# A change to a kernel

A Trainium2 kernel in Tile. Each change is traced through the code before it is run; then its result is given, and at the end why.

## The inputs

From the reference program:

~~~python
D_MODEL = 1024
BATCH = 1
SEQ = 512
DEPTH = 2
CHUNK = 64
N_MIXERS = 2
N_SB_LAYERS = (DEPTH + 1) // 2
N_TM_LAYERS = DEPTH // 2
SB_HEADS = 16
SB_HEAD_DIM = D_MODEL // SB_HEADS
SB_QBLOCK = 128
TM_CHUNK = 128
TM_GROUPS = 8
TM_GROUP_DIM = D_MODEL // TM_GROUPS
D_FF = -(-8 * D_MODEL // (3 * 256)) * 256
EPS = 1e-6
kernel_name = "hybrid_stickbreak_tokenmlp_swiglu"
_drawn_inputs = setup_inputs
def setup_inputs(seed: int = 0) -> dict:
    key = jax.random.key(seed)
    ks = jax.random.split(key, 24)
    D = D_MODEL
    def nrm(k, shape, s):
        return jax.random.normal(k, shape, jnp.float32) * s
    return {
        "x": nrm(ks[0], (BATCH, SEQ, D), 1.0),
        "c": nrm(ks[1], (BATCH, D), 1.0),
        "mix_ada_w": nrm(ks[2], (DEPTH, D, 3 * D), 0.5 * D ** -0.5),
        "mix_ada_b": nrm(ks[3], (DEPTH, 3 * D), 0.02),
        "mix_pre_g": 1.0 + nrm(ks[4], (DEPTH, D), 0.02),
        "mix_post_g": 1.0 + nrm(ks[5], (DEPTH, D), 0.02),
        "sb_w_qkv": nrm(ks[6], (N_SB_LAYERS, D, 3 * D), D ** -0.5),
        "sb_w_o": nrm(ks[7], (N_SB_LAYERS, D, D), D ** -0.5),
        "tm_w_in": nrm(ks[8], (N_TM_LAYERS, D, 2 * D), D ** -0.5),
        "tm_ln_g": 1.0 + nrm(ks[9], (N_TM_LAYERS, D), 0.02),
        "tm_w_s": nrm(ks[10], (N_TM_LAYERS, TM_GROUPS, TM_CHUNK, TM_CHUNK), TM_CHUNK ** -0.5),
        "tm_b_s": 1.0 + nrm(ks[11], (N_TM_LAYERS, TM_GROUPS, TM_CHUNK), 0.02),
        "tm_w_out": nrm(ks[12], (N_TM_LAYERS, D, D), D ** -0.5),
        "ffn_ada_w": nrm(ks[13], (DEPTH, D, 3 * D), 0.5 * D ** -0.5),
        "ffn_ada_b": nrm(ks[14], (DEPTH, 3 * D), 0.02),
        "ffn_pre_g": 1.0 + nrm(ks[15], (DEPTH, D), 0.02),
        "ffn_post_g": 1.0 + nrm(ks[16], (DEPTH, D), 0.02),
        "ffn_w_gate": nrm(ks[17], (DEPTH, D, D_FF), D ** -0.5),
        "ffn_w_up": nrm(ks[18], (DEPTH, D, D_FF), D ** -0.5),
        "ffn_w_down": nrm(ks[19], (DEPTH, D_FF, D), D_FF ** -0.5),
    }
def setup_inputs(seed=0):
    import zlib
    import numpy as np
    out = dict(_drawn_inputs(seed))
    spreads = {}
    factors = {'mix_pre_g': 5.84,
     'mix_post_g': 6.536,
     'tm_ln_g': 59.49,
     'tm_b_s': 52.241,
     'ffn_pre_g': 5.039,
     'ffn_post_g': 22.288}
    for name, (base, spread) in spreads.items():
        noise = np.random.default_rng([zlib.crc32(name.encode()), seed]).standard_normal(out[name].shape)
        drawn = base * np.exp(spread * noise) if base else spread * noise
        out[name] = __import__('jax').numpy.asarray(drawn.astype(out[name].dtype))
    for name, factor in factors.items():
        out[name] = (out[name] * factor).astype(out[name].dtype)
    return out
~~~

## The kernel

This version passes the check below. Parts that the changes do not touch are left out, as marked.

~~~python
from contextlib import ExitStack
import numpy as np
import concourse.bass as bass
import concourse.tile as tile
from concourse import mybir
from concourse._compat import with_exitstack
F32 = mybir.dt.float32
F32R = mybir.dt.float32r
AF = mybir.ActivationFunctionType
ALU = mybir.AluOpType
P = 128
T = 512
NT = T // P
D = 1024
KD = D // P
DFF = 2816
KF = DFF // P
NPAIR = 8
EPS = 1e-6
NF = KF // 2
PAIRS = (tuple(range(NF)), (2, 4, 0, 6, 7, 1, 9, 10, 3, 5, 8))
SEVEN = ((2, 4, 6, 7, 9), (2, 4, 6, 7, 9, 10))
NLAST = 3
@with_exitstack
def trunk(ctx: ExitStack, tc: tile.TileContext, A: dict, out: bass.AP):
    nc = tc.nc
    consts = ctx.enter_context(tc.tile_pool(name="consts", bufs=1))
    wraw = ctx.enter_context(tc.tile_pool(name="wraw", bufs=2))
    wpool = ctx.enter_context(tc.tile_pool(name="wpool", bufs=5))
    adas = ctx.enter_context(tc.tile_pool(name="adas", bufs=1))
    npool = ctx.enter_context(tc.tile_pool(name="npool", bufs=2))
    small = ctx.enter_context(tc.tile_pool(name="small", bufs=4))
    s4 = ctx.enter_context(tc.tile_pool(name="s4", bufs=28))
    dram = ctx.enter_context(tc.tile_pool(name="dram", bufs=1, space=bass.MemoryType.DRAM))
    psum = ctx.enter_context(tc.tile_pool(name="psum", bufs=1, space=bass.MemoryType.PSUM))
# ... lines 36 to 38 left out
    def nm(s):
        uid[0] += 1
        return f"{s}_{uid[0]}"
    def slot(dt, name, a=2, b=512):
        return s4.tile([P, a, b], dt, tag="s4", name=nm(name))
    def bank(name, tag="b"):
        return psum.tile([P, 512], F32, tag=tag, bufs=6 if tag == "b" else 2, name=nm(name))
# ... lines 46 to 49 left out
        def __getattr__(self, op):
            def call(*args, **kw):
                b = getattr(nc.vector, op)(*args, **kw)
                if self.chain and self.prev is not None:
                    order(b, self.prev)
                self.prev = b
                return b
            return call
    dve = Vector()
    def pe_op(b):
        if pe["chain"] and pe["prev"] is not None:
            order(b, pe["prev"])
        pe["prev"] = b
    def order(b, before):
        tc.add_manual_dep(
            b.ins, before.ins.name,
            mybir.DependencyInfo(mybir.DependencyClass.NoSync, mybir.DependencyReason.DATA),
            reason="order",
        )
    def mm(o, l, r, start, stop, after=None):
        b = nc.tensor.matmul(o, l, r, start=start, stop=stop, skip_group_check=True)
        pe_op(b)
        if after is not None:
            order(b, after)
    last_tp = [None]
    def transpose(o, i):
        last_tp[0] = nc.tensor.transpose(o, i, ident)
        pe_op(last_tp[0])
    def mm3(o, lh, ll, rh, rl, start, stop):
        mm(o, lh, rh, start, False)
        mm(o, lh, rl, False, False)
        mm(o, ll, rh, False, stop)
    def load(dst, src):
        nc.sync.dma_start(out=dst, in_=src)
    def split(hi, lo, src, hi_dve=False):
        if hi_dve:
            dve.tensor_copy(hi, src)
        else:
            act.activation(hi, src, AF.Copy)
        dve.tensor_tensor(lo, src, hi.bitcast(F32), ALU.subtract)
# ... lines 90 to 96 left out
    def wload():
        src, a, b, key = stream[len(raws)]
        if src is None:
            raws.append(block_loads(key[1]))
            return
        raw = wraw.tile([P, a, b], F32, tag="raw", name=nm("raw"))
        load(raw[:], src)
        raws.append(raw)
    def wemit():
# ... lines 106 to 114 left out
        raw = raws[n]
# ... lines 116 to 119 left out
        if key[0] == "wqk" and key[1]:
            act.activation(h[:], raw[:], AF.Copy)
            nc.vector.tensor_tensor(l[:], raw[:], h[:].bitcast(F32), ALU.subtract)
            if len(raws) == n + 1 and stream[n + 1][3][0] == "wqk":
                wload()
        else:
            act.activation(h[:], raw[:], AF.Copy)
            last_low[0] = nc.vector.tensor_tensor(l[:], raw[:], h[:].bitcast(F32), ALU.subtract)
        got.append((h, l))
    def wtile(a, b):
        turn[0] = (turn[0] + 1) % sum(c for _, c in wpools)
        pool = wpools[0][0] if turn[0] < wpools[0][1] else wpools[1][0]
        return (
            pool.tile([P, a, b], F32R, tag="wh", name=nm("wh")),
            pool.tile([P, a, b], F32R, tag="wl", name=nm("wl")),
        )
    def block_loads(idx):
        x = wraw.tile([P, KD, P], F32, tag="raw", name=nm("rawx"))
        y = fwork["raw"].tile([P, KD, P], F32, tag="raw2", name=nm("rawy"))
        load(x[:], A["wx"][idx])
        load(y[:], A["wy"][idx])
        return x, y
    def blocks(xr, yr):
# ... lines 143 to 145 left out
        b21 = [fp.tile([P, 4, P], F32R, tag=f"b21{i}", name=nm("b21")) for i in range(2)]
        split(b21[0][:], b21[1][:], yr[:, 0:4, :])
        f13 = fp.tile([P, KD, P], F32, tag="f13", name=nm("f13"))
# ... lines 149 to 156 left out
        f24 = fp.tile([P, KD, P], F32, tag="f24", bufs=1, name=nm("f24"))
# ... lines 158 to 161 left out
        def half(t, i):
            return lambda k: (t[0][:, 4 * i + k, :], t[1][:, 4 * i + k, :])
        return {
            "B11": half(x, 0), "B22": half(x, 1), "B21": half(b21, 0),
            "T1": half(t13, 0), "T3": half(t13, 1), "T2": half(t24, 0), "T4": half(t24, 1),
        }
    def down_blocks(raw):
        h, l = wtile(4, 256)
        split(h[:, 0:3, :], l[:, 0:3, :], raw[:, 0:3, :])
        f = fwork["pool"].tile([P, 4, 256], F32, tag="f24", bufs=1, name=nm("f"))
# ... lines 172 to 178 left out
        W = {n: (h[:, i, :], l[:, i, :]) for i, n in enumerate(("B11", "B21", "B22"))}
# ... lines 180 to 182 left out
    def wget(src, look=3):
        n = taken[0]
        taken[0] += 1
        while len(got) < min(n + 1 + look, len(stream)):
            wemit()
        assert stream[n][3] == src, (stream[n][3], src)
        return got[n]
    def wadd(key, a, b, *idx):
        ap = A[key]
        stream.append((ap[idx], a, b, (key,) + idx))
    NH = 3
    NU = 5
# ... lines 195 to 228 left out
    st0 = tc.tile_pool(name="st0", bufs=1)
    stp = st0.__enter__()
    def ada0_raw(b, q):
        nk, n = (4, 256) if b < 2 else (2, 512)
        raw = stp.tile([P, nk, n], F32, tag="ra", bufs=8, name=nm("ada0"))
        load(raw[:], A["ada0s"][b, q] if b < 2 else A["ada0p"][b - 2, q])
        return raw
    cT = consts.tile([P, KD], F32, name="cT")
    load(cT[:], A["c"])
    x0, a0 = [], []
    for tt in range(NT):
# ... lines 240 to 242 left out
        if tt == 0:
            identt = consts.tile([P, P], F32, name="identt")
            load(identt[:], A["consts"][:, 0, :])
            cols = consts.tile([P, 4, KD], F32, name="cols")
            load(cols[:], A["cols"])
        elif tt == 3:
            a0.extend(ada0_raw(0, q) for q in range(2))
    wload()
# ... lines 251 to 253 left out
    ones_r = consts.tile([P, P], F32R, name="ones")[:]
    epsb = consts.tile([P, 1], F32, name="epsb")
    dve.memset(epsb[:], EPS)
    oneb = consts.tile([P, 2], F32, name="oneb")
# ... lines 258 to 260 left out
    sc = consts.tile([P, KD], F32, name="sc")
# ... lines 262 to 265 left out
    def ada_stt(acc, w, kk):
        dve.scalar_tensor_tensor(
            acc, w, sc[:, kk : kk + 1], acc, ALU.mult, ALU.add
        )
    ada = {}
    class Bg:
        def __init__(self, *parts, slots=0, lag=None, gap=2):
            self.slots = slots
            self.lag = slots if lag is None else lag
            self.gap = gap
            self.bank = lambda: bank("adaps", "p")
            self.parts = [
                (n, int(s), int(s) + (n != "G"), {"G": 2, "A": 1, "B": 0}[n]) for n, s in parts
            ]
            self.gen = self.run()
        def run(self):
            for name, at, s, part in self.parts:
# ... lines 283 to 287 left out
                for k in range(KD + self.lag):
                    if k < KD:
                        if self.slots:
                            raw = slot(F32, "rawada", 1, D)[:, 0, :]
                        else:
                            raw = fwork["raw"].tile([P, D], F32, tag="raw2", name=nm("rawada"))[:]
# ... lines 294 to 298 left out
            for name, at, s, part in self.parts:
                acc = ada[name, at]
                if part:
                    row = A["pre_g"] if part == 1 else A["post_g"]
                    g = slot(F32, "g", 1, D)[:, 0, :]
                    load(g, row[s : s + 1, :].to_broadcast([P, D]))
                for b in range(2):
                    c = slice(b * 512, (b + 1) * 512)
                    h = adas.tile([P, 512], F32R, tag="acch", name=nm("acch"))
                    l = adas.tile([P, 512], F32R, tag="accl", name=nm("accl"))
                    split(h[:], l[:], acc[:, c])
                    for _ in range(self.gap):
                        yield
                    ps = self.bank()
                    mm(ps[:], ones_r, h[:], True, False, last_tp[0])
                    mm(ps[:], ones_r, l[:], False, True)
                    if part == 0:
                        act.activation(acc[:, c], ps[:], AF.Copy)
                    elif part == 1:
                        dve.scalar_tensor_tensor(acc[:, c], ps[:], 1.0, g[:, c], ALU.add, ALU.mult)
                    else:
                        dve.tensor_tensor(acc[:, c], ps[:], g[:, c], ALU.mult)
        def step(self, n=1):
            while n and next(self.gen, self) is not self:
                n -= 1
            return n
    def rms(part, first=None):
        bias = epsb
        if first is not None:
            bias = small.tile([P, 1], F32, tag="ss", name=nm("ss"))
            dve.tensor_scalar(bias[:], first, 1.0 / D, EPS, ALU.mult, ALU.add)
        sd = small.tile([P, 1], F32, tag="sd", name=nm("sd"))
        last_sqrt[0] = act.activation(sd[:], part, AF.Sqrt, bias=bias[:], scale=1.0 / D)
        r = small.tile([P, 1], F32, tag="r", name=nm("r"))
        return sd, r
    def new_hT():
        return [
            (slot(F32R, "hTh"), slot(F32R, "hTl")) for _ in range(KD // 2)
        ]
    def hTk(hT, k, lo, n):
        h, l = hT[k // 2]
        return h[:, k % 2, lo : lo + n], l[:, k % 2, lo : lo + n]
    def hB(hT, k, lo, n):
        h, l = hT[lo // 256, k // 4]
        lo %= 256
        return h[:, k % 4, lo : lo + n], l[:, k % 4, lo : lo + n]
    def boundary(s, tt, y, xin, hT, S, tag):
        halves = [slice(0, 512), slice(512, D)]
        sq = [small.tile([P, 1], F32, tag=f"sq{hf}", name=nm("sq")) for hf in range(2)]
        t = npool.tile([P, D], F32, tag="n", name=nm("t"))
# ... lines 349 to 356 left out
        xd[tt] = dram.tile([P, D], F32, tag=f"x{tt}", bufs=2, name=nm("xd"))
        nc.gpsimd.dma_start(out=xd[tt][:], in_=x)
        sx = small.tile([P, 1], F32, tag="sx", name=nm("sx"))
# ... lines 360 to 365 left out
        for q in range(2):
            ps = bank("tp", tag)
            for k in range(4):
                kk = q * 4 + k
# ... lines 370 to 380 left out
            late.append(a)
        return lambda: sums(S, tt, late)
    def sums(S, tt, a):
        if S is None or tt < 2:
            return
        c = slice((tt - 2) * P, (tt - 1) * P)
# ... lines 387 to 389 left out
        f, g = [npool.tile([P, 2, 4, P], F32, tag="n", name=nm("fs")) for _ in range(2)]
        c0, c1 = [S["c", q][:, :, c] for q in range(2)]
        def part(n, f):
            split(S[n][0][:, :, c], S[n][1][:, :, c], f)
# ... lines 394 to 402 left out
    def x_load(tt):
        t = slot(F32, "x", 1, D)[:, 0, :]
        load(t, xd[tt][:] if tt in xd else A["x"][tt * P : (tt + 1) * P, :])
        return t
    def out_proj(s, nk, get_act, wkey, J, bg, hT, nxt=(), pre=None, S=None, steps=0, bg2=None):
        last = 0 if steps else 3
        mid = min(nk - J, -(-8 * len(bg.parts) // steps) + 1) if steps else None
        yp = None
        y = [[None, None] for _ in range(NT)]
        def step(k, tt, a, w, halves=(0, 1)):
            for hf in halves:
                if k == 0 or k == mid and tt == last:
                    y[tt][hf] = bank("y", "p" if tt == last else "b")
                mm3(
                    y[tt][hf][:],
                    a[0][:, tt * P : (tt + 1) * P], a[1][:, tt * P : (tt + 1) * P],
                    w[0][:, 0, hf * 512 : (hf + 1) * 512],
                    w[1][:, 0, hf * 512 : (hf + 1) * 512],
                    k == 0 or k == mid and tt == last, k == nk - 1 or k + 1 == mid and tt == last,
                )
        npre = 0
# ... lines 424 to 427 left out
        for k in range(nk - J):
            a = get_act(k)
            w = pre["w"][k] if k < npre else wget(wkey(k))
            for tt in range(NT):
                if k >= npre or tt not in pre["y"]:
                    step(k, tt, a, w)
            bg.step(steps)
            if bg2 is not None and mid is not None and k >= mid:
                bg2.step(1)
            if k + 1 == mid:
                yp = slot(F32, "yp")
                for hf in range(2):
                    act.activation(yp[:, hf, :], y[last][hf][:], AF.Copy)
                bg.step(99)
        bg.step(99)
        tail = [
            (k, get_act(k), wget(wkey(k), J + 1 if k == nk - J else 0))
            for k in range(nk - J, nk)
        ]
# ... lines 447 to 449 left out
        for tt in range(NT):
            for hf in range(2):
                for k, a, w in tail:
                    step(k, tt, a, w, (hf,))
            if tt == last and yp is not None:
                for hf in range(2):
                    dve.tensor_tensor(yp[:, hf, :], y[tt][hf][:], yp[:, hf, :], ALU.add)
                y[tt] = [yp[:, hf, :] for hf in range(2)]
            if tt < 2:
                boundary(s, tt, y[tt], xin, hT, S, "p" if last == 0 else "b")
                xs[tt + 2] = x_load(tt + 2)
        evacs, late = [], []
        for n, tt in enumerate((2, 3)):
            if nxt:
                evacs.append(nxt[n]())
            late.append(boundary(s, tt, y[tt], xin, hT, S, "p" if tt == 3 else "b"))
        if nxt:
            evacs.append(nxt[2]())
# ... lines 468 to 473 left out
    def sqrt_table():
        with tc.issue_after(last_act[0].ins):
            nc.scalar.preload_act_table_set("sqrt_and_others")
    bg0, bg = Bg("G0", slots=3, gap=1), Bg("A0", "B0", lag=1, gap=1)
    def ada_step(n=1):
        bg.step(bg0.step(n))
    add = consts.tile([P, KD, 2], F32, name="add")
    dve.tensor_copy(add[:, :, 1], cols[:, 1, :])
    dve.tensor_scalar(add[:, :, 0], cols[:, 0, :], 1.0, None, ALU.add)
    mul = consts.tile([P, KD, 2], F32, name="mul")
# ... lines 484 to 486 left out
    def norm0(tt):
        xt = x0[tt]
        junk = npool.tile([P, D], F32, tag="n", name=nm("junk"))
        sx = small.tile([P, 1], F32, tag="sx", name=nm("sx"))
        act.activation(junk[:], xt, AF.Square, accum_out=sx[:])
        sd, r1 = rms(sx[:])
        dve.reciprocal(r1[:], sd[:])
        dve.tensor_scalar(xt, xt, r1[:, 0:1], None, ALU.mult)
    def turn0(tt):
        xt = x0[tt]
        for q in range(2):
            ps = bank("tp0")
            for k in range(4):
                kk = q * 4 + k
                transpose(ps[:, k * P : (k + 1) * P], xt[:, kk * P : (kk + 1) * P])
            for k2 in range(2):
                dst = xhT[q * 2 + k2][:, :, tt * P : (tt + 1) * P]
                src = ps[:, k2 * 256 : (k2 + 1) * 256].rearrange("p (a b) -> p a b", a=2)
                if q and tt < 2:
                    dve.tensor_copy(dst, src)
                else:
                    act.activation(dst, src, AF.Copy)
    hT = new_hT()
    U = [[slot(F32R, "U", 4, 256) for _ in range(NT)] for _ in range(2)]
    def v_step(vb, hf, k, w):
        for tt in range(NT):
            a, b = hTk(hT, k, tt * P, P)
            mm3(vb[tt][:], a, b, w[0][:, k % 2, :], w[1][:, k % 2, :], k == 0, k == KD - 1)
    def v_evac(vb, tile2):
        vf = [tile2() for _ in range(2)]
        vf = [vf[tt // 2][:, tt % 2, :] for tt in range(NT)]
        for tt in range(NT):
            act.activation(vf[tt], vb[tt][:], AF.Copy)
        return vf
    TURNS = (2, 3, 0, 1)
    def shifted(vf, tt, vs):
        if tt == NT - 1:
            nc.gpsimd.memset(vs[96:P, :], 0.0)
        nc.gpsimd.dma_start(out=vs[0 : P - 1, :], in_=vf[tt][1:P, :])
        if tt < NT - 1:
            nc.gpsimd.dma_start(out=vs[P - 1 : P, :], in_=vf[tt + 1][0:1, :])
        return vs
    def u_step(vf, hf, tt, vs):
        b = dve.tensor_tensor(vs, vs, vf[tt], ALU.subtract)
        if not dve.chain:
            order(b, last_low[0])
        src = vs.rearrange("p (a e c) -> p a e c", a=4, e=2)
        dst = U[hf][tt][:].rearrange("p a (q c) -> p a q c", q=4)
        split(dst[:, :, 0::3, :], dst[:, :, 1:3, :], src)
    onec = oneb[:, 0:1]
    def ada0_sum(raws, n, nk, tag="acch"):
        acc = adas.tile([P, 512], F32, tag=tag, name=nm("acc"))
        nc.gpsimd.memset(acc[:, :n], 0.0)
        for q, raw in enumerate(raws):
            for k in range(nk):
                ada_stt(acc[:, :n], raw[:, k, :], q * nk + k)
        return acc
    def cols0(k):
        ps = bank("ab0", "p")
        mm(ps[:, 0:4], ident, add[:, k : k + 2, :].rearrange("p n a -> p (n a)"), True, False)
        return ps
    def sums0(ps, acc, k):
        for i in range(4):
            mm(ps[:, i : i + 1], acc[:, i * P : (i + 1) * P], onec, False, i == 3)
        ab = small.tile([P, 2, 2], F32, tag="ab", name=nm("ab"))
        dve.tensor_tensor(
            ab[:], ps[:, :4].rearrange("p (n a) -> p n a", a=2), mul[:, k : k + 2, :], ALU.mult
        )
        return ab
    def row0(raws):
        ps = bank("ab0", "p")
        for q, raw in enumerate(raws):
            for k in range(4):
                mm(ps[0:1, :256], sc[:, q * 4 + k : q * 4 + k + 1], raw[:, k, :], q + k == 0, q * 4 + k == 7)
        row = stp.tile([P, 256], F32, tag="row", bufs=2, name=nm("row"))
        dve.tensor_copy(row[0:1, :], ps[0:1, :256])
        ps = bank("ab0", "p")
        for i in range(2):
            mm(ps[:, i : i + 1], row[0:1, i * P : (i + 1) * P], oneb[0:1, 0:1], True, True)
        return ps
    def scales(ps, k):
        ab = small.tile([P, 2, 2], F32, tag="ab", name=nm("ab"))
        dve.tensor_tensor(ab[:, 0, :], ps[:, :2], add[:, k, :], ALU.add)
        dve.tensor_tensor(ab[:, 0, :], ab[:, 0, :], mul[:, k, :], ALU.mult)
        return ab
    def h0(ab, i, k):
        xk = xhT[k // 2][:, k % 2, :]
        act.activation(xk, xk, AF.Identity, scale=ab[:, i, 0:1], bias=ab[:, i, 1:2])
        h, l = hTk(hT, k, 0, T)
        split(h, l, xk)
    wv0, wqk0 = [], []
    def qk0_step(k):
        for w, pb in zip(wqk0, (pq0, pk0)):
            h, l = hTk(hT, k, 0, T)
            mm3(pb[:], w[0][:, k, :], w[1][:, k, :], h, l, k == 0, k == KD - 1)
# ... lines 582 to 594 left out
    wqk0.append(wget(("wqk", 0, 0), 0))
    vb = [bank("v0") for _ in range(NT)]
    pq0, pk0 = bank("pq"), bank("pk")
    v_step(vb, 0, 0, wv0[0])
    h0(scales(ab1, 1), 0, 1)
    wqk0.append(wget(("wqk", 0, 1), 0))
    wload()
    acc = ada0_sum(a2, 512, 2)
    for b in range(1, 4):
        ps = cols0(2 * b)
        if b > 1:
            v_step(vb, 0, 2 * b - 2, wv0[b - 1])
        qk0_step(2 * b - 2)
        an = [ada0_raw(b + 2, q) for q in range(4)] if b < 3 else []
        if b == 1:
            v_step(vb, 0, 1, wv0[0])
        ab = sums0(ps, acc, 2 * b)
        h0(ab, 0, 2 * b)
        wv0.append(wget(("wv", 0, b), 0))
        h0(ab, 1, 2 * b + 1)
        if b < 3:
            wload()
            acc = ada0_sum(an, 512, 2, ("acch", "accl")[b % 2])
        if b > 1:
            v_step(vb, 0, 2 * b - 1, wv0[b - 1])
        if b == 2:
            bg0.step(3)
        qk0_step(2 * b - 1)
        if b == 3:
            bg0.step(1)
    for k in (6, 7):
        v_step(vb, 0, k, wv0[3])
        bg0.step(1)
        qk0_step(k)
        bg0.step(1)
    cc = stp.tile([P, P], F32, name="cc")
    load(cc[:], A["consts"][:, 2, :])
    act.activation(ones_r, cc[:], AF.Copy)
    st0.__exit__(None, None, None)
    fwork["raw"] = ctx.enter_context(tc.tile_pool(name="wraw2", bufs=2))
    vf0 = v_evac(vb, lambda: slot(F32, "vf"))
    vs0 = [slot(F32, "vs") for _ in range(2)]
    vs0 = {tt: shifted(vf0, tt, vs0[tt // 2][:, tt % 2, :]) for tt in TURNS}
    o8 = []
    with tc.tile_pool(name="att", bufs=1) as att, tc.tile_pool(name="att2", bufs=2) as att2:
        qk = {}
        def evac_q(i, pq):
            q = slot(F32R, "q")
            act.activation(q[:, 0, :], pq[:], AF.Copy, scale=0.125)
            dve.scalar_tensor_tensor(
                q[:, 1, :], pq[:], 0.125, q[:, 0, :].bitcast(F32), ALU.mult, ALU.subtract
            )
            qk[i] = [q]
        def evac_k(i, pk):
            kt = slot(F32R, "k")
            split(kt[:, 0, :], kt[:, 1, :], pk[:])
            qk[i].append(kt)
        early = {"y": {3: [None, None], 2: [None, None]}, "w": []}
        def filler():
            for i in range(1, NPAIR):
                for e, evac in enumerate((evac_q, evac_k)):
                    pb = bank("pqk", "p")
                    w = wget(("wqk", i, e))
                    for k in range(KD):
                        h, l = hTk(hT, k, 0, T)
                        mm3(pb[:], w[0][:, k, :], w[1][:, k, :], h, l, k == 0, k == KD - 1)
                        if k == KD - 1:
                            evac(i, pb)
                        yield
            early["w"].extend(wget(("wo", k)) for k in range(NEARLY))
            for tt, y in early["y"].items():
                tok = slice(tt * P, (tt + 1) * P)
                for k, w in enumerate(early["w"]):
                    for hf in range(2):
                        if k == 0:
                            y[hf] = bank("y", "p" if tt == 3 else "b")
                        c = slice(hf * 512, (hf + 1) * 512)
                        mm3(
                            y[hf][:], o8[k][:, 0, tok], o8[k][:, 1, tok],
                            w[0][:, 0, c], w[1][:, 0, c], k == 0, False,
                        )
                        yield
        NEARLY = 4
        FIRST = (8, 9)
        FILLS = (2, 3, 2, 2, 2, 2, 3)
        LAST = (2, 2, 2, 2, 2, 1, 1), (1, 2, 1, 1, 1, 1, 1), (2, 0, 2, 0, 2, 2, 0)
        fgen = filler()
        def fill(n, at=None):
            for j in range(n):
                next(fgen, None)
                if at is not None and j in [min(a, n - 1) for a in at]:
                    ada_step()
        B31, B2, B0 = (3, 1), (2,), (0,)
        gaps = {}
        for js in (B31, B2, B0):
            at, n = {}, 0
            for h in range(2):
                for j in js:
                    at[h, j] = n
                    n += T - P * j + 1
            t = att.tile([P, -(-n // 16) * 16], F32, name=nm("ones"))[:, : n - 1]
            nc.gpsimd.memset(t, 0.0)
            for o in at.values():
                if o:
                    nc.gpsimd.memset(t[:, o - 1 : o], 1.0)
                load(t[:, o : o + P], A["consts"][:, 1, :])
            gaps[js] = t, at, n - 1
        g = att.tile([P, 1040], F32, name="ga")
        nc.gpsimd.memset(g[:], 0.0)
        left = {True: [att.tile([P, 1040], F32, name=nm("left")) for _ in range(3)],
                False: [att.tile([P, 528], F32, name=nm("left"))]}
        def attend(i):
            weights, fs = {}, []
            vhf = i // 4
            def layout(js):
                offs, N = {}, 0
                for j in js:
                    offs[j] = N
                    N += T - P * j
                return offs, N
            def scores(js):
                q, kt = qk[i]
                offs, N = layout(js)
                for j in js:
                    o, n = offs[j], T - P * j
                    js_ = slice(j * P, (j + 1) * P)
                    for t, (a, b) in enumerate(((0, 0), (0, 1), (1, 0))):
                        for h in range(2):
                            hr = slice(64 * h, 64 * h + 64)
                            mm(
                                zb[h][:, o : o + n], q[hr, a, js_], kt[hr, b, j * P : T],
                                j == js[0] and t == 0, t == 2,
                            )
                tri, at, M = gaps[js]
                free = left[js[0] != 2]
                r = free.pop(0)
                free.append(r)
                with tc.issue_after(table.ins):
                    for h in range(2):
                        for j in js:
                            o, n = at[h, j], T - P * j
                            last_act[0] = act.activation(
                                g[:, o : o + n], zb[h][:, offs[j] : offs[j] + n], AF.Sigmoid, scale=-1.0
                            )
                dve.tensor_tensor_scan(r[:, :M], g[:, :M], tri, 1.0, ALU.mult, ALU.max)
                for h in range(2):
                    for j in js:
                        weights[h, j] = r, at[h, j]
            turned = {}
            def flip(blocks, h):
                ps = tw[h]
                n = 0
                for jj, js in blocks:
                    for j in js:
                        r, o = weights[h, j]
                        o += (jj - j) * P
                        transpose(ps[:, n : n + P], r[:, o : o + P])
                        n += P
                ar = att2.tile([P, 2, T], F32R, tag="ar", name=nm("ar"))
                act.activation(ar[:, 0, :n], ps[:, :n], AF.Identity, bias=minus)
                dve.scalar_tensor_tensor(
                    ar[:, 1, :n], ps[:, :n], 1.0, ar[:, 0, :n].bitcast(F32),
                    ALU.subtract, ALU.subtract,
                )
                turned[blocks[0][0], h] = ar
            def values(blocks, h, stop):
                ar = turned[blocks[0][0], h]
                start = blocks is LATE
                n = 0
                for jj, js in blocks:
                    w = len(js) * P
                    for e in range(2):
                        mm(
                            av[h][:, js[0] * P : js[0] * P + w],
                            U[vhf][jj][:, i % 4, h * P : (h + 1) * P], ar[:, e, n : n + w],
                            start and n + e == 0, stop and jj == 3 and e == 1,
                        )
                    n += w
            def gather():
                f = slot(F32, "of", 1, 512)[:, 0, :]
                fs.append(f)
                for h in range(2):
                    main, cross = [slice(64 * e, 64 * e + 64) for e in (h, 1 - h)]
                    act.activation(f[main, :], av[h][cross, :], AF.Copy)
                for h in range(2):
                    main = slice(64 * h, 64 * h + 64)
                    dve.tensor_tensor(f[main, :], av[h][main, :], f[main, :], ALU.add)
            def part():
                o = slot(F32R, "o")
                o8.append(o)
                split(o[:, 0, :], o[:, 1, :], fs[0])
            return scores, flip, values, gather, part
        with tc.issue_after(last_sqrt[0].ins):
            table = nc.scalar.preload_act_table_set("sigmoid_and_others")
        pe["chain"] = True
        evac_q(0, pq0)
        evac_k(0, pk0)
        LATE = ((2, (2,)), (3, (2, 3)))
        EARLY = ((0, (0,)), (1, (0, 1))), ((2, (0, 1)), (3, (0, 1)))
        vb = [bank("v1") for _ in range(NT)]
        zb = [bank("z") for _ in range(2)]
        bg0.bank = bg.bank = lambda: zb[0]
        cur = attend(0)
        for k in range(KD):
            if k % 2 == 0:
                wv = wget(("wv", 1, k // 2))
            v_step(vb, 1, k, wv)
            if k in (3, 5):
                cur[0](B31 if k == 3 else B2)
            if k in (1, 2, 6):
                ada_step()
            if k > 3:
                tt = TURNS[k - 4]
                u_step(vf0, 0, tt, vs0[tt])
        vf1 = v_evac(vb, lambda: npool.tile([P, 2, 512], F32, tag="n", name=nm("vf")))
        def shifted1(n):
            vs = att.tile([P, 512], F32, tag="vs", name=nm("vs"))
            return shifted(vf1, TURNS[n], vs[:])
        vs1 = shifted1(0)
        dve.chain = True
        tw = [bank("tw") for _ in range(2)]
        av = [bank("av") for _ in range(2)]
        fill(3, (1,))
        cur[0](B0)
        for n in FIRST:
            fill(n, (0, 2, 4, 6))
        for i in range(NPAIR):
            scores, flip, values, gather, part = cur
            more = i + 1 < NPAIR
            F = iter(FILLS if i < 5 else LAST[i - 5])
            flip(LATE, 0)
            flip(LATE, 1)
            if i:
                last_part()
            fill(next(F))
            if more:
                cur = attend(i + 1)
                cur[0](B31)
            fill(next(F), (1,))
            values(LATE, 0, False)
            values(LATE, 1, False)
            fill(next(F))
            flip(EARLY[0], 0)
            flip(EARLY[0], 1)
            if i < 4:
                u_step(vf1, 1, TURNS[i], vs1)
                vs1 = shifted1(i + 1) if i < 3 else None
            fill(next(F))
            if more:
                cur[0](B2)
            fill(next(F), (1,))
            values(EARLY[0], 0, False)
            values(EARLY[0], 1, False)
            flip(EARLY[1], 0)
            flip(EARLY[1], 1)
            fill(next(F))
            if more:
                cur[0](B0)
            fill(next(F), (1,) if i > 3 else ())
            values(EARLY[1], 0, True)
            values(EARLY[1], 1, True)
            gather()
            last_part = part
        last_part()
        for _ in fgen:
            pass
        ada_step(99)
        pe["chain"] = dve.chain = False
    wpool2 = ctx.enter_context(tc.tile_pool(name="wpool2", bufs=1))
    wpools.append((wpool2, 1))
    def act_split(src):
        t = slot(F32R, "as")
        split(t[:, 0, :], t[:, 1, :], src)
        return t[:, 0, :], t[:, 1, :]
    jpool = ctx.enter_context(tc.tile_pool(name="jpool", bufs=1))
    junk = jpool.tile([P, D], F32, name="junk")
    fpool = ctx.enter_context(tc.tile_pool(name="fpool", bufs=2))
    fwork["pool"] = fpool
    class Ffn:
        def __init__(self, s, li, hT, S):
            self.s, self.li, self.hT, self.S = s, li, hT, S
            self.act = []
            self.ws = {}
        def w(self, f, look):
            if f not in self.ws:
                self.ws[f] = [wget(("wgu", self.li, f, e), look) for e in range(2)]
            return self.ws[f]
        def unit(self, f, lo, n, look=3):
            w = self.w(f, look)
            g = bank("gu")
            gp, up = g[:, :n], g[:, n:]
            for pb, ww in ((gp, w[0]), (up, w[1])):
                for k in range(KD):
                    h, l = hB(self.hT, k, lo, n)
                    mm3(pb, ww[0][:, k, :], ww[1][:, k, :], h, l, k == 0, k == KD - 1)
            def evac():
                if f // 2 == len(self.act):
                    self.act.append(slot(F32, "act"))
                st = fpool.tile([P, 768], F32, tag="e", name=nm("silu"))
                last_act[0] = act.activation(st[:, :n], gp, AF.Silu)
                dve.tensor_tensor(
                    self.act[f // 2][:, f % 2, lo : lo + n], st[:, :n], up, ALU.mult
                )
            return evac
        def first(self):
            return [lambda f=f: self.unit(f, 0, 256, 2) for f in range(NH)]
        def seven(self, f):
            W = wget(("blocks", (self.li, f - NH)), 1)
            R1, R2, R3 = [bank(n)[:, :256] for n in ("r1", "r2", "r3")]
            S = {n: (lambda k, t=self.S[n]: (t[0][:, k, :], t[1][:, k, :])) for n in "1234"}
            S["A11"] = lambda k: hB(self.hT, k, 0, 256)
            S["A12"] = lambda k: hB(self.hT, k + 4, 0, 256)
            S["A22"] = lambda k: hB(self.hT, k + 4, 256, 256)
            def product(o, a, b, start, stop):
                for k in range(4):
                    h, l = S[a](k)
                    wh, wl = W[b](k)
                    mm3(o, wh, wl, h, l, start and k == 0, stop and k == 3)
            e = fpool.tile([P, 3, 256], F32, tag="e", name=nm("e"))
            gu = npool.tile([P, 2, T], F32, tag="n", name=nm("gu"))
            lo, hi = slice(0, 256), slice(256, T)
            s1, u1, s5 = [e[:, i, :] for i in range(3)]
            product(R1, "A11", "B11", True, False)
            act.activation(s1, R1, AF.Copy)
            product(R2, "A12", "B21", True, True)
            dve.tensor_tensor(gu[:, 0, lo], R2, s1, ALU.add)
            product(R3, "1", "T1", True, False)
            act.activation(s5, R3, AF.Copy)
            product(R1, "2", "T2", False, False)
            act.activation(u1, R1, AF.Copy)
            product(R3, "4", "B22", False, True)
            dve.tensor_tensor(gu[:, 1, lo], R3, u1, ALU.subtract)
            product(R1, "3", "T3", False, False)
            dve.tensor_tensor(gu[:, 1, hi], s5, R1, ALU.subtract)
            def rest():
                product(R1, "A22", "T4", False, True)
                act.activation(gu[:, 0, lo], gu[:, 0, lo], AF.Silu)
                last_act[0] = act.activation(gu[:, 0, hi], R1, AF.Silu)
                if f // 2 == len(self.act):
                    self.act.append(slot(F32, "act"))
                dve.tensor_tensor(
                    self.act[f // 2][:, f % 2, :], gu[:, 0, :], gu[:, 1, :], ALU.mult
                )
            return rest
        def units(self, bg0):
            for f in range(NH):
                self.unit(f, 256, 256)()
            for f in range(NH, KF):
                self.seven(f)()
                if f % 3:
                    bg0.step(1)
            bg0.step(99)
        def run(self, bg0, bg, bg2, steps, nhT, nxt, nS=None):
            self.units(bg0)
            out_proj(
                self.s, KF, lambda k: act_split(self.act[k // 2][:, k % 2, :]),
                lambda k: ("wdown", k), 4, bg, nhT, nxt, None, nS, steps, bg2,
            )
        def last(self, bg0):
            self.units(bg0)
            G = ada["G", 3].rearrange("p (h q c) -> p h q c", h=2, q=2)
            kept = {}
            def operands(q, p):
                a = self.act[p]
                t = slot(F32R, "ah"), slot(F32R, "al")
                split(t[0][:], t[1][:], a[:])
                def A(e, c):
                    return lambda s: [
                        u[:, c, s * 256 + e * P : s * 256 + e * P + P] for u in t
                    ]
                ops = {f"A{e + 1}{c + 1}": A(e, c) for e in range(2) for c in range(2)}
                if p not in SEVEN[q]:
                    return ops
                if p not in kept:
                    f = slot(F32, "S", 4, 256)
                    kept[p] = f
                    v = a[:].rearrange("p c (s e t) -> p c s e t", s=2, e=2)
                    S1, S2, S3, S4 = [
                        f[:, i, :].rearrange("p (s t) -> p s t", s=2) for i in range(4)
                    ]
                    dve.tensor_tensor(S1, v[:, 0, :, 1, :], v[:, 1, :, 1, :], ALU.add)
                    dve.tensor_tensor(S2, S1, v[:, 0, :, 0, :], ALU.subtract)
                    dve.tensor_tensor(S3, v[:, 0, :, 1, :], v[:, 0, :, 0, :], ALU.subtract)
                    dve.tensor_tensor(S4, v[:, 1, :, 0, :], S2, ALU.subtract)
                f = kept[p]
                g = slot(F32R, "Sh", 4, 256), slot(F32R, "Sl", 4, 256)
                split(g[0][:], g[1][:], f[:])
                def S(i):
                    return lambda s: [u[:, i, s * P : (s + 1) * P] for u in g]
                ops.update({f"S{i + 1}": S(i) for i in range(4)})
                return ops
            def eight(p, O, W, banks, s, es, start):
                w = [[t[:, 2 * c : 2 * c + 2, :] for t in W] for c in range(2)]
                for e in es:
                    for c in range(2):
                        h, l = O[f"A{e + 1}{c + 1}"](s)
                        o = banks["XY"[e], s][:].rearrange("p (h c) -> p h c", h=2)
                        mm3(o, h, l, w[c][0], w[c][1], start and c == 0, False)
            SUMS = (
                ("Z", 0, "A11", "B11"), ("W", 0, "S1", "T1"), ("Z", 1, "S2", "T2"),
                ("W", 1, "S3", "T3"), ("X", 0, "A12", "B21"), ("X", 1, "S4", "B22"),
                ("Y", 0, "A22", "T4"),
            )
            def seven(O, W, banks, fresh):
                for n, i, a, b in SUMS:
                    for s in range(2):
                        h, l = O[a](s)
                        mm3(
                            banks[n, s][:, i * 256 : (i + 1) * 256], h, l, *W[b],
                            (n, s) in fresh, False,
                        )
                        fresh.discard((n, s))
            def common(banks):
                us = []
                for s in range(2):
                    u = fpool.tile([P, 4, 256], F32, tag="f13", name=nm("u"))
                    z = [banks["Z", s][:, i * 256 : (i + 1) * 256] for i in range(2)]
                    w = [banks["W", s][:, i * 256 : (i + 1) * 256] for i in range(2)]
                    act.activation(u[:, 0, :], z[0], AF.Copy)
                    dve.tensor_tensor(u[:, 3, :], z[1], u[:, 0, :], ALU.add)
                    dve.tensor_tensor(u[:, 1, :], w[0], u[:, 3, :], ALU.add)
                    dve.tensor_tensor(u[:, 2, :], w[1], u[:, 3, :], ALU.add)
                    dve.tensor_tensor(u[:, 3, :], w[0], u[:, 2, :], ALU.add)
                    us.append(u)
                return us
            def whole(us, banks, tt, q):
                s, e = tt // 2, tt % 2
                y = ys[q, s][:, e, :]
                u = us[s][:, 2 * e : 2 * e + 2, :].rearrange("p a c -> p (a c)")
                dve.tensor_tensor(y, banks["XY"[e], s][:], u, ALU.add)
                sq = small.tile([P, 1], F32, tag=f"sq{q}{tt}", bufs=1, name=nm("sq"))
                act.activation(junk[:, q * 512 : (q + 1) * 512], y, AF.Square, accum_out=sq[:])
                yv = y.rearrange("p (h c) -> p h c", h=2)
                return sq, yv
            def weigh(yv, q):
                dve.tensor_tensor(yv, yv, G[:, :, q, :], ALU.mult)
            ys = {}
            half = {}
            O = operands(0, PAIRS[0][0])
            for q in range(2):
                banks = {(n, s): bank(n, "p" if n == "W" else "b") for n in "ZWXY" for s in range(2)}
                fresh = set(banks)
                tail = []
                us = None
                for n, p in enumerate(PAIRS[q]):
                    W = wget(("wdn", q, p), 2)
                    now = O
                    if n + 1 < NF or q == 0:
                        O = operands(*((q, PAIRS[q][n + 1]) if n + 1 < NF else (1, PAIRS[1][0])))
                    if p in SEVEN[q]:
                        seven(now, W, banks, fresh)
                        if p == [i for i in PAIRS[q] if i in SEVEN[q]][-1]:
                            us = common(banks)
                    elif q == 1 and n >= NF - NLAST:
                        tail.append((p, now, W))
                    else:
                        for s in range(2):
                            eight(p, now, W, banks, s, (0, 1), ("X", s) in fresh)
                            fresh -= {("X", s), ("Y", s)}
# ... lines 1054 to 1077 left out
    def u_unit(hT, m, lo, n, w):
        ub = bank("u")
        for k in range(KD):
            for c in range(0, n, 256):
# ... lines 1082 to 1086 left out
        def evac():
            if m // 2 == len(u4):
                u4.append(slot(F32, "u"))
            last_act[0] = act.activation(
                u4[m // 2][:, m % 2, lo : lo + n], ub[:, :n], AF.Gelu_apprx_tanh
            )
        return evac
    uw = {}
    STEPS = 2
    def u_first(hT, ms):
        ev = []
        for m in ms:
            uw[m] = wget(("win_u", m), 1)
            ev.append(u_unit(hT, m, 0, 256, uw[m]))
        return lambda: [e() for e in ev]
    def gmlp(bg, hT, nhT, nS, nxt):
        wsr = wraw.tile([P, KD, P], F32, tag="raw", name="wsr")
# ... lines 1104 to 1114 left out
        def v_mm(vb, tt, k, w):
            a, b = hB(hT, k, tt * P, P)
            mm3(vb[tt][:], a, b, w[0][:, k % 2, :], w[1][:, k % 2, :], k == 0, k == KD - 1)
        def v_gelu(vb, tt, hf):
            act.activation(
                vt[tt][:, 0, hf * 512 : (hf + 1) * 512], vb[tt][:], AF.Gelu_apprx_tanh
            )
        vb = [bank("v") for _ in range(NT)]
        for k in range(KD):
            if k % 2 == 0:
                wv = wget(("win_v", 0, k // 2))
            for tt in range(NT):
                v_mm(vb, tt, k, wv)
            bg.step(STEPS)
        for tt in range(NT):
            v_gelu(vb, tt, 0)
        vb = [bank("v") for _ in range(NT)]
        for k in range(4):
            if k % 2 == 0:
                wv = wget(("win_v", 1, k // 2))
            for tt in range(NT):
                v_mm(vb, tt, k, wv)
            bg.step(STEPS)
        bg.step(99)
        tail = [wget(("win_v", 1, j)) for j in (2, 3)]
        st = small.tile([P, NT, 2, 6], F32, tag="bns", bufs=1, name=nm("bns"))
        mv = small.tile([P, NT, 2], F32, tag="mv", bufs=1, name=nm("mv"))
# ... lines 1142 to 1148 left out
        sd = small.tile([P, 28], F32, tag="sd4", bufs=1, name=nm("sd4"))[:, :NT]
        act.activation(sd, mv[:, :, 1], AF.Sqrt, bias=epsb[:])
        r = small.tile([P, NT], F32, tag="r4", bufs=1, name=nm("r4"))
# ... lines 1152 to 1159 left out
        def mix(m):
            um = u4[m // 2][:, m % 2, :]
            sv = bank("sv")
            for n in range(NT):
                mm3(
# ... lines 1165 to 1168 left out
            t = fpool.tile([P, 768], F32, tag="e", name=nm("svt"))[:, :T]
# ... lines 1170 to 1179 left out
        def part(k):
            w = wget(("wout", k), 2)
            pre["w"].append(w)
            for tt, y in pre["y"].items():
                for hf in range(2):
                    if k == 0:
                        y[hf] = bank("y", "p" if tt == 3 else "b")
                    c = slice(hf * 512, (hf + 1) * 512)
                    tok = slice(tt * P, (tt + 1) * P)
# ... lines 1189 to 1197 left out
        out_proj(
            2, KD, lambda k: sp[k], lambda k: ("wout", k), 4, bg, nhT, nxt, pre, nS,
        )
    hT1, hT2, hT3 = {}, {}, {}
    S1, S3 = {}, {}
    f0, f1 = Ffn(1, 0, hT1, S1), Ffn(3, 1, hT3, S3)
    out_proj(
        0, KD, lambda k: (o8[k][:, 0, :], o8[k][:, 1, :]), lambda k: ("wo", k),
        4, bg, hT1, f0.first(), early, S1,
    )
    bg2 = Bg("A2", "B2", lag=1, gap=3)
    f0.run(
        Bg("G1", slots=1), Bg("A1", "B1", "G2"), bg2, 2, hT2,
        [lambda a=a: u_first(hT2, range(a, min(a + 2, NU))) for a in range(0, NU, 2)],
    )
    gmlp(bg2, hT2, hT3, S3, f1.first())
# ... lines 1214 to 1216 left out
    def fout(w):
        m = w.shape[1] // P
        return w.reshape(KD, P, m, P).transpose(2, 1, 0, 3)
    def blocks(a, b):
        return (
            np.concatenate([a[:, :, :4], b[:, :, 4:]], 2),
            np.concatenate([a[:, :, 4:], b[:, :, :4]], 2),
        )
    def slabs(w):
        return w.reshape(-1, P, 1, w.shape[1])
    def vhalf(w):
        return w.reshape(4, 2, P, 2, 512).transpose(3, 0, 2, 1, 4)
# ... lines 1229 to 1286 left out
def kernel(**inputs):
# ... lines 1288 to 1292 left out
    for k, v in _layout(i).items():
        arrays["in_" + k] = v
        aps[k] = nc.dram_tensor("in_" + k, v.shape, mybir.dt.from_np(v.dtype), kind="ExternalInput").ap()
    out = nc.dram_tensor("out_0", (T, D), F32, kind="ExternalOutput").ap()
# ... lines 1297 to 1301 left out
~~~

## The check

Each version is built for the chip and then run in the instruction-level simulator with its race detector on. The run must end, and the outputs must be finite and agree with the reference within bounds. A version can fail by a data race, a semaphore race, a deadlock, NaN or inf, wrong values, a read of memory that it has not written, or a refusal by the build. The simulator fills memory that was never written with NaN and refuses most reads of bytes that still belong to an earlier tile. Tile gives a tile its slot at its first write; tiles of one tag take their slots in the order in which the code first writes them, while other ready work may be reordered; a deadlock over slots is found when the kernel is built.

## Change 1, to the kernel above

~~~diff
--- before.py
+++ after.py
@@ -793,7 +793,7 @@
         EARLY = ((0, (0,)), (1, (0, 1))), ((2, (0, 1)), (3, (0, 1)))
         vb = [bank("v1") for _ in range(NT)]
         zb = [bank("z") for _ in range(2)]
-        bg0.bank = bg.bank = lambda: zb[0]
+        bg.bank = lambda: zb[0]
         cur = attend(0)
         for k in range(KD):
             if k % 2 == 0:
@@ -814,10 +814,12 @@
         dve.chain = True
         tw = [bank("tw") for _ in range(2)]
         av = [bank("av") for _ in range(2)]
+        turn_av = iter(av)
+        bg0.bank = lambda: zb[0]
         fill(3, (1,))
         cur[0](B0)
         for n in FIRST:
-            fill(n, (0, 2, 4, 6))
+            fill(n, (2, 6))
         for i in range(NPAIR):
             scores, flip, values, gather, part = cur
             more = i + 1 < NPAIR
~~~

### Trace

1. The hunks.
- Hunk 1: before `attend(0)` only `bg.bank` becomes `zb[0]`. `bg0.bank` keeps `bank("adaps", "p")`, tag "p", two banks.
- Hunk 2a: `turn_av = iter(av)` makes a Python iterator that no printed line reads.
- Hunk 2b: `bg0.bank = lambda: zb[0]` now comes just before `fill(3, (1,))`.
- Hunk 2c: the `FIRST` fills step the ada work at j = 2, 6 instead of 0, 2, 4, 6. It shifts every later use of `zb[0]` by `Bg`.

2. Yield counts. The end of the k loop in `run` (294-298) is left out, as are 283-287. The working count is one yield per k of `range(KD + self.lag)`. It fits `bg0.step(3)` as three loads ahead for lag 3. `bg0` then has 11 yields plus 2 gap yields, and its 14th next ends it. `bg` has 2*9 = 18 plus 4, and its 23rd next ends it. Its bank calls fall in nexts 20, 21, 22 and 23.

3. Does hunk 1 change a bank? `bg0` takes 3+1+4 = 8 nexts before attention and three at k = 1, 2, 6, so 11. `fill(3, (1,))` gives the 12th, which loads g, splits and yields at the gap. The first bank call is in the 13th, after the new assignment. It is `zb[0]` in both versions. Had a call come sooner, a "p" bank would serve once `pq0` or `pk0` is evacuated. The iterator emits nothing. These two edits are harmless.

4. The ada calls, before: `FIRST` gives 8, calls 13 to 20. Call 14 ends `bg0` and passes its step on, so `bg` has 7 nexts. Pairs 0-3 add 2 each (15), pair 4 adds 3 (18), pair 5 adds 3 (21). In pair 6 next 22 is at the second fill and 23 at the fifth, before `cur[0](B0)`. All ada use of `zb[0]` ends before the last scores.

5. After: `FIRST` gives 4, calls 13 to 16, so `bg` has 3. Pairs 0-3 reach 11, pair 4 reaches 14, pair 5 reaches 17, pair 6 reaches 20. In pair 7, `LAST[2]` is (2, 0, 2, 0, 2, 2, 0): its second and last fills are empty, and its fifth gives next 21. Nexts 22 and 23 come in `ada_step(99)`. So matmuls into `zb[0]` occur in pair 7 and after the loop.

6. Does a value get lost there? Each call writes `ps` with start True, a second matmul adds, and the evacuation reads it. No scores remain by then, and scores before next 20 are read by the sigmoid first, an order Tile keeps. The values would be sound.

7. Does the longer life of `zb[0]` matter to tag "b", with `bufs=6`? The filler has 7*2*8 = 112 projection items and 16 output items. Fills: 20 before pair 0, 80 in pairs 0-4 (100), 12 in pair 5 (112), 8 in pair 6 (120), 8 in pair 7 (128). `early["y"]` lists tt 3 first, from "p". Items 121 and 122 are tt = 2, k = 0, hf 0 and 1: `bank("y", ... "b")`, first written by the first fill(2) of pair 7.

8. The six "b" banks at that point are zb (2), tw (2) and av (2). Pair 7 still runs `flip(EARLY...)` on both `tw` and `values` on both `av`. Only the zb pair could come free. `zb[1]` is done after the last scores and serves `y[2][0]`. `y[2][1]` needs `zb[0]`, whose remaining accessors are nexts 21 to 23.

9. Could those matmuls run ahead of item 122? `pe["chain"]` is True, and `mm` and `transpose` each call `pe_op`, which orders every PE instruction behind the previous one. Item 122 precedes next 21 in the chain. It needs the bank that next 21 and later still hold, and they need item 122 issued. The later tw and av work is behind item 122 as well. This is a cycle no schedule avoids. In the old order `zb[0]` had no access after pair 6, so both banks were free.

10. Other places: `raw2` tiles are taken in the same order with lag 1 and two bufs, only later. `ada["A",0]` and `["B",0]` are still finished by `ada_step(99)`, before `boundary`. No new operand or space appears.

11. Weighing: the slot cycle over tag "b" is certain under the count of step 2 and is met at build. The one doubt is the unseen yield: with only 8 per part, `bg` would end in pair 6 and the cycle would vanish. The forecast is a deadlock over PSUM slots.

Verdict before the run: it deadlocks (chance of passing: 17 in 100).

### Result

The version deadlocked.

~~~text
DeadlockException: Deadlock detected!
Tile wh_315_2065 (needed by I-2067, InstActivation from kernel.py::126) is waiting for a slot of tag 'wh' of pool 'wpool' (bufs=5); all of that tag's slots are held by wh_274_1744, wh_284_1832, wh_295_1934, wh_309_2053, wh_312_2059.
Tile raw_351_2385 (needed by I-2386, InstDMACopy from kernel.py::83) is waiting for a slot of tag 'raw' of pool 'wraw' (bufs=2); all of that tag's slots are held by raw_314_2063, raw_317_2069.
Tile rawy_451_2826 (needed by I-2828, InstDMACopy from kernel.py::83) is waiting for a slot of tag 'raw2' of pool 'wraw2' (bufs=2); all of that tag's slots are held by rawy_437_2797, rawy_439_2801.
Tile y_336_2224 (needed by I-2225, InstMatmult from kernel.py::70) is waiting for a slot of tag 'b' of pool 'psum' (bufs=6); all of that tag's slots are held by av_161_834, av_162_835, tw_159_832, tw_160_833, y_335_2220, z_132_640.
Tile acch_339_2263 (needed by I-2265, InstActivation from kernel.py::88) is waiting for a slot of tag 'acch' of pool 'adas' (bufs=1); all of that tag's slots are held by acch_329_2188.
If the tiles on a line above must be live at the same time, raise bufs= for their tag or give some of them another tag.
  line 1299, in kernel: with tile.TileContext(nc) as tc:
~~~

## Trying a fix

Steps 7 to 9 found it: y_336 is the `y[2][1]` that finds tag 'b' held by two av, two tw, y_335 and z_132, likely `zb[0]`. Four steps lost in `FIRST` must return before pair 4; the empty last-fill tuple of pairs 0 to 3 offers four.

~~~diff
--- before.py
+++ after.py
@@ -853,5 +853,5 @@
             if more:
                 cur[0](B0)
-            fill(next(F), (1,) if i > 3 else ())
+            fill(next(F), (1,))
             values(EARLY[1], 0, True)
             values(EARLY[1], 1, True)
~~~

`FIRST` keeps its two steps per fill, leaving `bg` at 3; pairs 0 to 3 now add three each and reach 15, as before the change. From pair 4 the schedule matches the passing kernel: 18, 21, then 22 and 23 before the last B0 scores, so `zb[0]` is free for the early outputs. The new steps only touch loads and sums, with no bank call. The small risk is the left-out part of `run`. Chance of passing: 93 in 100.

The patched version passed the check.

The run confirms that the four added calls remove the deadlock in the check; the patched version was not run on a chip. The patch cures the fault and keeps every hunk of the change; the thinning of `FIRST` stays, its steps moved to the last fills of pairs 0 to 3. "must return before pair 4" is too strong: `at` positions in fills of pairs 4 to 6 could also carry them. By the counts three of the four would do, with next 23 in the last fill of pair 6, still ahead of item 121.

## Why change 1 failed

A tile keeps its PSUM slot until its last access, and a bank borrowed through `bg.bank` counts among those accesses; a matmul chained in front of that access cannot wait for the same slot. The rule comes from the code's `pe_op` chain and the message. Before the change the eight `FIRST` calls protected these lines: they put next 23 in pair 6, ahead of the `y[2]` tiles.

On a chip. The build stops while the instructions are being ordered, so no program exists and nothing reaches a chip.

The trace in hindsight. The forecast was right. Steps 5, 7 and 9 decided it, and they hold on a recount. Step 3 is false in 'a "p" bank would serve once `pq0` or `pk0` is evacuated': both come from `bank("pq"), bank("pk")`, tag "b"; the "p" banks there are the `ab0` ones. The forecast does not rest on it. Step 2 rested on left-out lines for one yield per k; the message settles the doubt of step 11. Counted by the printed `nm` calls, `acch_329` is named in the last fill of pair 6 and `acch_339` in the fifth fill of pair 7, after `y_336`, so `bg` is still running there, as nexts 20 and 21 require. The patched version showed no second fault.

To carry over. When a change thins out or moves the calls that drive a background generator borrowing another tile's PSUM bank, recount in which trip its last borrowed access falls. Compare that with the first write of the next tile that needs the slot, above all where a chain fixes the matmul order.
